# A change to a kernel

A Trainium2 kernel in raw Bass. Each change is traced through the code before it is run; then its result is given, and at the end why.

## The inputs

From the reference program:

~~~python
D_MODEL = 1024
BATCH = 1
SEQ = 256
DEPTH = 1
CHUNK = 64
RET_HEADS = 4
RET_HEAD_DIM = D_MODEL // 8
RET_WIDTH = RET_HEADS * RET_HEAD_DIM
POOL_WINDOWS = (2, 4, 8, 16)
POOL_GROUPS = len(POOL_WINDOWS)
POOL_GROUP_DIM = D_MODEL // 8
POOL_WIDTH = POOL_GROUPS * POOL_GROUP_DIM
MIX_WIDTH = RET_WIDTH + POOL_WIDTH
IN_WIDTH = 4 * RET_WIDTH + POOL_WIDTH
D_FF = ((8 * D_MODEL // 3 + 127) // 128) * 128
CONV_WIDTH = 3
ROPE_BASE = 10000.0
LN_EPS = 1e-5
RMS_EPS = 1e-6
DEEPNORM_ALPHA = (2.0 * DEPTH) ** 0.25
DEEPNORM_BETA = (8.0 * DEPTH) ** -0.25
Q_BLOCK = 128
HG_HEADS = 8
HG_DK = 128
HG_DV = D_MODEL // HG_HEADS
HG_KW = HG_HEADS * HG_DK
HG_VW = HG_HEADS * HG_DV
FOX_HEADS = 8
FOX_DH = 128
FOX_W = FOX_HEADS * FOX_DH
MEM_LEN = 256
MEM_HEADS = 4
MEM_DH = D_MODEL // MEM_HEADS
D_FF_2 = 2816
N_BRANCH = 2
EPS = 1e-6
IN_SPLITS = [HG_KW, HG_KW, HG_VW, HG_VW, FOX_W, FOX_W, FOX_W, FOX_HEADS, N_BRANCH * D_MODEL]
IN_COLS = sum(IN_SPLITS)
def setup_inputs(seed=0):
    out = dict(first_inputs(seed))
    for name, value in second_inputs(seed + 1).items():
        if name != "x":
            out[name + "_2"] = value
    return out
def setup_inputs(seed=0):
    import zlib
    import numpy as np
    out = dict(_drawn_inputs(seed))
    spreads = {}
    factors = {'conv_b': 8.0, 'b_gate_2': 8.0, 'ffn2_pre_g_2': 3.106, 'ffn2_post_g_2': 4.236}
    for name, (base, spread) in spreads.items():
        noise = np.random.default_rng([zlib.crc32(name.encode()), seed]).standard_normal(out[name].shape)
        drawn = base * np.exp(spread * noise) if base else spread * noise
        out[name] = __import__('jax').numpy.asarray(drawn.astype(out[name].dtype))
    for name, factor in factors.items():
        out[name] = (out[name] * factor).astype(out[name].dtype)
    return out
~~~

## The kernel

This version passes the check below. Parts that the changes do not touch are left out, as marked.

~~~python
from contextlib import ExitStack
import numpy as np
import concourse.bass as bass
from concourse import mybir
ALU = mybir.AluOpType
ACT = mybir.ActivationFunctionType
F32 = mybir.dt.float32
F32R = mybir.dt.float32r
BF16 = mybir.dt.bfloat16
U8 = mybir.dt.uint8
AX_X = mybir.AxisListType.X
P = 128
S = 256
TT = S // P
D = 1024
KC = D // P
NB = 512
RH = 4
FF = 2816
FC = FF // P
FB = FF // 256
CHUNK = 64
WIDTHS = (2, 4, 8, 16)
HH = 8
HALF = HH // 2
# ... lines 26 to 28 left out
SLOTS = 6
# ... lines 30 to 38 left out
BLOCKS = (("win1", 5), ("wout1", 2), ("up1", FB), ("down1", 0), ("upA", FB), ("downA", 0),
          ("win2", 18), ("brA", 2), ("brB", 2), ("mk", 2), ("wout2", 2), ("mva", 1), ("mq", 2), ("mvb", 1), ("mo", 2),
          ("upB", FB), ("downB", 0))
# ... lines 42 to 46 left out
FROWS = 32 + HH
# ... lines 48 to 50 left out
    _hf, _k = divmod(_n, len(HG_STEPS) // 2)
    HG_SLOT[8 + len(HG_STEPS) // 2 * _hf + _k].append(_n)
FOX_SLOT = {u: [] for u in range(36)}
for _n in range(HH + 2):
    FOX_SLOT[26 + _n].append(_n)
OA_SLOT = {30 + _g: _g for _g in range(4)}
def unit_starts():
    out, n = {}, 0
    for name, k in BLOCKS:
        out[name] = n
# ... lines 61 to 71 stand in the diff
    return out
MEM_ORDER = (("mqT", 0), ("mqT", 1), ("ms", 0), ("ms", 1), ("mp", 0), ("mp", 1), ("mqT", 2), ("mqT", 3),
             ("mo", 0), ("mo", 1), ("ms", 2), ("ms", 3), ("mp", 2), ("mp", 3), ("mo", 2), ("mo", 3))
def aux_plan():
    order, out, used = [], {}, [0] * 8
    def use(key, bank=None):
        n = len(order)
        bank = 4 + n % 4 if bank is None else bank
        order.append(key)
        out[key] = (n, bank, used[bank])
        used[bank] += 1
# ... lines 83 to 87 left out
    for what in "qk":
        for g in range(2):
            use(("rT" + what, g))
    for g in range(2):
        use(("poolT", g))
    for h in range(RH):
        use(("rscore", h))
    for g in range(2):
        use(("pooly", g))
    for tt in range(TT):
# ... lines 98 to 104 stand in the diff
    for j in range(FB):
        use(("hA", j), 4 + j % 2)
    splits("m2")
    for u in range(36):
        j, last = u // 2, u % 2 == 1
        if u == 3:
            use(("flog", 0))
        if u == 7:
            use(("flog", 1))
        if u >= 2 and last and WIN2[j - 1][0] in ("f", "q", "fq", "fk"):
# ... lines 115 to 137 left out
    for key in MEM_ORDER:
# ... lines 139 to 143 left out
HALVES = {"wout1": (1, 0), "mo": (0, 1)}
HALF_ORDER = {"wout1": ((1, 1), (0, 1), (0, 0), (1, 0)), "mo": ((0, 0), (1, 0), (0, 1), (1, 1))}
UNIT = unit_starts()
PAIR = pair_plan()
AUX = aux_plan()
NS = {name: TT * n for n, name in enumerate(NORMS)}
NS["mix_half"] = NS["ret0"]
def build(nc, dram, out_dram):
    ctx = ExitStack()
    with ctx:
        nc_sem = {}
        def sem(name):
            if name not in nc_sem:
                nc_sem[name] = ctx.enter_context(nc.semaphore(name))
            return nc_sem[name]
# ... lines 159 to 168 left out
        rest = place("rest", [P, SLOTS, 4 * NB], F32R, base)
        high = place("high", [P, SLOTS, 4 * NB], F32R, base + 48 * KB)
        x = place("x", [P, TT, D], F32, base + 96 * KB)
        y = place("y", [P, TT, D], F32, base + 104 * KB)
        xt_high = place("xt_high", [P, KC, S], F32R, base + 112 * KB)
        xt_rest = place("xt_rest", [P, KC, S], F32R, base + 120 * KB)
        gains = place("gains", [P, GSLOTS, D], F32, base + 128 * KB)
        at = base + 140 * KB
        small = {}
        for name, shape, dt in (
# ... lines 179 to 185 left out
            at = -(-marks[name][1] // 32) * 32
# ... lines 187 to 193 left out
        for name, shape, after in (("convw", [P, FC * 3], 0), ("convb", [P, FC], 288), ("pscale", [P, 4], 384),
                                   ("lbl", [P, 2, HH], 416), ("flb", [P, HH], 480), ("lb", [P, 4, HH], 512)):
# ... lines 196 to 201 left out
        gv = place("gv", [P, 2, TT, NB], F32, area + 44 * KB)
        conv = place("conv", [P, 2, 2, S], F32, area + 52 * KB)
        convs = place("convs", [P, 2, S], F32, area + 56 * KB)
# ... lines 205 to 272 left out
        ps = ctx.enter_context(nc.psum_tensor("ps", [P, 8, NB], F32))
        pair_of = [ps[:, 2 * n:2 * n + 2, :] for n in range(2)]
        unit_landed = [sem(f"unit_landed{n}") for n in range(SLOTS)]
        unit_high, unit_rest, unit_used = sem("unit_high"), sem("unit_rest"), sem("unit_used")
        pair_taken = [sem(f"pair_taken{n}") for n in range(2)]
        aux_done = sem("aux_done")
        aux_taken = [None] * 4 + [sem(f"aux_taken{n}") for n in range(4, 8)]
# ... lines 280 to 317 left out
        def taken(name, j):
            n, used = PAIR[name, j]
            return n, used + 1
        def filled(name, j):
            if name in HALVES:
                return UNIT[name] + 4
            if dict(BLOCKS)[name]:
                return UNIT[name] + 2 * j + 2
            return UNIT[name] + FB
        def gain_of(u):
            for n, name in enumerate(("upA", "upB")):
                if UNIT[name] <= u < UNIT[name] + 2 * FB:
                    half = (u - UNIT[name]) % 2
# ... lines 331 to 333 left out
        TILE_SIGNALS = (("wout1", 2), ("down1", 3), ("downA", 3), ("wout2", 1), ("mo", 2), ("downB", 3))
        def product_at(name, tt, n):
            before = sum(k for other, k in TILE_SIGNALS[:[o for o, _ in TILE_SIGNALS].index(name)])
# ... lines 337 to 345 left out
        def _(sync):
# ... lines 347 to 358 left out
            def load(u, parts):
                slot = u % SLOTS
# ... lines 361 to 413 left out
        def _(pool):
# ... lines 415 to 423 left out
            def rotate(j, dst):
                pool.wait_ge(pair_taken[j], taken("win1", j)[1])
# ... lines 426 to 447 left out
            for n, name in enumerate(GAINS):
# ... lines 449 to 452 left out
                if name == "mem_kv":
                    pool.wait_ge(aux_done, AUX["fo", HH - 1][0] + 1)
# ... lines 455 to 459 left out
        def _(pe):
            done = [0]
            def unit(u, products, between=None):
                slot = u % SLOTS
                pe.wait_ge(unit_rest, u + 1)
                for n, (sh, sr, c, out, first, last) in enumerate(products):
                    if between and n == len(products) // 2:
                        between()
                    wh, wr = high[:, slot, c:c + NB], rest[:, slot, c:c + NB]
                    pe.matmul(out, sh, wh, start=first, stop=False)
                    pe.matmul(out, sh, wr, start=False, stop=False)
                    mm = pe.matmul(out, sr, wh, start=False, stop=last)
                mm.then_inc(unit_used, 1)
            def chunk_products(name, j, half, tt, th=xt_high, tr=xt_rest):
# ... lines 474 to 477 left out
                at = HALVES.get(name, (0, 1))[half]
                return [(th[:, 4 * at + k, tt * P:(tt + 1) * P], tr[:, 4 * at + k, tt * P:(tt + 1) * P], k * NB,
                         pair_of[n][:, tt, :], half == 0 and k == 0, half == 1 and k == 3) for k in range(4)]
            def wait_pair(name, j):
                n, used = PAIR[name, j]
                if used:
                    pe.wait_ge(pair_taken[n], used)
# ... lines 485 to 489 left out
            def by_tiles(u, passes, before=None):
                for tt in range(TT):
                    for k, (n, products, signal) in enumerate(passes(tt)):
                        slot = (u + n) % SLOTS
                        if tt == 0:
                            pe.wait_ge(unit_rest, u + n + 1)
                        if before:
                            before(tt, k)
                        for sh, sr, c, out, first, last in products:
                            wh, wr = high[:, slot, c:c + NB], rest[:, slot, c:c + NB]
                            pe.matmul(out, sh, wh, start=first, stop=False)
                            pe.matmul(out, sh, wr, start=False, stop=False)
                            mm = pe.matmul(out, sr, wh, start=False, stop=last)
                        if signal:
                            mm.then_inc(signal, 1)
            def tile_transposes(key, src, ready, tt, parts=(0, 1)):
                for q in parts:
                    ready(tt, q)
                    transposes((key, 2 * tt + q), [src(tt, 4 * q + c) for c in range(4)])
            def first_units(name, key, src, ready):
                def before(tt, n):
# ... lines 511 to 513 left out
                    if n == 0:
                        tile_transposes(key, src, ready, tt, (1,))
                    if n < 2:
                        wait_taken((key, 2 * tt + n))
                    elif tt == 0:
                        tile_transposes(key, src, ready, 1, (0,))
                by_tiles(UNIT[name], lambda tt: [(n, chunk_products(name, n // 2, n % 2, tt), unit_used if tt else None)
                                                 for n in range(LEAD)], before)
# ... lines 522 to 525 left out
            def last_block(name, j):
                wait_pair(name, j)
                by_tiles(UNIT[name] + 2 * j, lambda tt: [(half, chunk_products(name, j, half, tt),
                                                          unit_used if tt else tile_done if half else None) for half in range(2)])
            def full_block(name, j, th=xt_high, tr=xt_rest):
                half_block(name, j, 0, th, tr)
                half_block(name, j, 1, th, tr)
            def down_products(kc, tt, n):
                return (ht_high[:, kc, tt * P:(tt + 1) * P], ht_rest[:, kc, tt * P:(tt + 1) * P],
                        (kc % 2) * 2 * NB + n * NB, pair_of[n][:, tt, :], kc == 0, kc == FC - 1)
            def down(name, i, then=None):
                if i == 0:
# ... lines 538 to 543 stand in the diff
                                wh, wr = high[:, UNIT[name] % SLOTS, c:c + NB], rest[:, UNIT[name] % SLOTS, c:c + NB]
                                pe.matmul(out, sh, wh, start=first, stop=False)
                                pe.matmul(out, sh, wr, start=False, stop=False)
                                mm = pe.matmul(out, sr, wh, start=False, stop=last)
                    mm.then_inc(unit_used, 1)
                elif i < FB - LEAD:
                    unit(UNIT[name] + i, [down_products(kc, tt, n) for kc in (2 * i, 2 * i + 1) for tt in range(TT) for n in range(2)])
                elif i == FB - 1:
                    start = FB - LEAD
                    def passes(tt):
                        for n in range(2):
                            for k in range(LEAD):
                                last = k == LEAD - 1
                                signal = unit_used if tt and n else tile_done if last else None
                                yield k, [down_products(kc, tt, n) for kc in (2 * (start + k), 2 * (start + k) + 1)], signal
                    def before(tt, k):
                        if then and tt == 1 and k == 2 * LEAD - 1:
                            then()
                    by_tiles(UNIT[name] + start, passes, before)
            def aux(key):
                n, bank, used = AUX[key]
                assert n == done[0], (key, n, done[0])
                done[0] += 1
                if used:
                    pe.wait_ge(aux_taken[bank], used)
                return ps[:, bank, :]
            def wait_taken(*keys):
                for key in keys:
                    _, bank, used = AUX[key]
                    pe.wait_ge(aux_taken[bank], used + 1)
            def transposes(key, sources, then=None):
                out = aux(key)
                for n, src in enumerate(sources):
                    mm = pe.transpose(out[:, n * P:(n + 1) * P], src, ident[:, :])
                mm.then_inc(aux_done, 1)
# ... lines 579 to 602 left out
            for tt in range(TT):
                for k, (sh, sr, c, out, first, last) in enumerate(chunk_products("win1", 0, 0, tt)):
                    if tt == 0:
                        pe.wait_ge(*((sem("lead_rest"), k + 1) if k < 3 else (unit_rest, 1)))
# ... lines 607 to 614 left out
                    wh, wr = high[:, 0, c:c + NB], rest[:, 0, c:c + NB]
                    pe.matmul(out, sh, wh, start=first, stop=False)
                    pe.matmul(out, sh, wr, start=False, stop=False)
                    mm = pe.matmul(out, sr, wh, start=False, stop=last)
            mm.then_inc(unit_used, 1)
            wait_taken(("x", 1), ("x", 3))
            tiles = [chunk_products("win1", 0, 1, tt) for tt in range(TT)]
            for k in range(4):
                pe.wait_ge(*((sem("lead_rest"), k + 4) if k < 3 else (unit_rest, 2)))
                for tt in range(TT):
                    sh, sr, c, out, first, last = tiles[tt][k]
                    wh, wr = high[:, 1, c:c + NB], rest[:, 1, c:c + NB]
                    pe.matmul(out, sh, wh, start=first, stop=False)
                    pe.matmul(out, sh, wr, start=False, stop=False)
                    mm = pe.matmul(out, sr, wh, start=False, stop=last)
            mm.then_inc(unit_used, 1)
# ... lines 631 to 639 left out
            pe.wait_ge(pair_taken[0], taken("win1", 2)[1])
            pe.wait_ge(consts1_landed, 16 * CONSTS1)
            for g in range(2):
                out = aux(("poolT", g))
                for c in range(2):
                    for tt in range(TT):
                        h = 2 * g + c
                        a, b = (0, P + WIDTHS[h]) if tt == 0 else (P, S)
                        mm = pe.matmul(out[:, c * S + a:c * S + b], rp[:, tt, h * P:(h + 1) * P],
                                       window[:, tt, h, a:b], start=(tt == 0), stop=(tt == TT - 1), skip_group_check=True)
                mm.then_inc(aux_done, 1)
# ... lines 651 to 659 left out
            for g in range(2):
                out = aux(("pooly", g))
                for c in range(2):
                    mm = pe.matmul(out[:, c * S:(c + 1) * S], wpool[:, 2 * g + c, :], pooled[:, 2 * g + c, :],
                                   start=True, stop=True)
                mm.then_inc(aux_done, 1)
            wait_taken(*(("rscore", h) for h in range(RH)))
            pe.wait_ge(pair_taken[1], taken("win1", 3)[1])
            for tt in range(TT):
                out = aux(("rout", tt))
                for h in range(RH):
                    o = out[:, h * P:(h + 1) * P]
                    v = [rv[:, t, h * P:(h + 1) * P] for t in range(TT)]
                    if tt == 0:
                        mm = pe.matmul(o, rsc[:, h, 0:P], v[0], start=True, stop=True)
                    else:
                        pe.matmul(o, rsc[:, h, P:S], v[0], start=True, stop=False)
                        mm = pe.matmul(o, rsc[:, h, S:S + P], v[1], start=False, stop=True)
                mm.then_inc(aux_done, 1)
# ... lines 679 to 687 left out
            def before(tt, k):
# ... lines 689 to 692 left out
            by_tiles(UNIT["wout1"] + 1, lambda tt: [(k, chunk_products("wout1", (0, 0, 1)[k], int(k > 0), tt),
                                                     unit_used if tt else tile_done if k else None) for k in range(3)], before)
            def f1_ready(tt, q):
                pe.wait_ge(x_ready, x_at("ln2", tt, q))
            def m2_ready(tt, q):
                pe.wait_ge(normed, normed_at("mix_pre", tt, q))
            def f2_ready(tt, q):
                pe.wait_ge(x_ready, x_at("mem_post", tt, q))
            def conv_transposes(j):
                pe.wait_ge(pair_taken[j % 2], taken("up1", j)[1])
# ... lines 703 to 717 stand in the diff
                first_units(u_name, key, from_x, ready)
                half_block(u_name, 1, 1)
                hidden_transposes(u_name, h_name, 0)
                for j in range(2, FB):
                    full_block(u_name, j)
                    hidden_transposes(u_name, h_name, j - 1)
                for i in range(FB):
                    if i == 2:
                        hidden_transposes(u_name, h_name, FB - 1)
                    wait_taken((h_name, i))
                    down(d_name, i, then)
            def hidden_transposes(u_name, h_name, j):
                n, count = taken(u_name, j)
                pe.wait_ge(pair_taken[n], count)
# ... lines 732 to 734 left out
            def fox_logits(part):
                if part == 0:
                    aux(("flog", 0))
                    pe.wait_ge(sem("wf_rest"), 1)
                out = ps[:, AUX["flog", 0][1], :]
                for kc in range(4 * part, 4 * part + 4):
                    for tt in range(TT):
                        xh, xr = xt_high[:, kc, tt * P:(tt + 1) * P], xt_rest[:, kc, tt * P:(tt + 1) * P]
                        o = out[:, 2 * tt * HH:2 * (tt + 1) * HH]
                        pe.matmul(o, xh, wf_parts[:, kc, :], start=(kc == 0 and tt == 0), stop=False, skip_group_check=True)
                        mm = pe.matmul(o[:, 0:HH], xr, wf_parts[:, kc, 0:HH], start=False,
                                       stop=(kc == KC - 1 and tt == TT - 1), skip_group_check=True)
                if part:
                    mm.then_inc(aux_done, 1)
            def levels(n):
# ... lines 750 to 753 left out
                if lv in LEVELS:
                    out = aux(("lv", hf, lv, 0))
                    for h in range(HALF):
                        for tt in range(TT):
# ... lines 758 to 761 left out
                            mm = pe.matmul(out[0:P - lv, c:c + P // 2], hqk[:, h, keys], q, start=True, stop=True)
                    mm.then_inc(aux_done, 1)
                    return
                for g in range(1 if lv else 2):
                    out = aux(("lv", hf, lv, g))
                    for c in range(4):
# ... lines 768 to 770 left out
                        if lv == 0:
                            mm = pe.matmul(o, hk[:, HALF * hf + h, t], hq[:, HALF * hf + h, t], start=True, stop=True)
                        else:
                            mm = pe.matmul(o, hqk[:, h, t], hqk[:, h, P:S] if tt is None else hqk[:, h, t],
                                           start=True, stop=True)
                    mm.then_inc(aux_done, 1)
            def level_outputs(hf):
                wait_taken(*(("lv", hf, v, g) for v in (0, *LEVELS, 128) for g in range(1 if v else 2)))
                for tt in range(TT):
                    out = aux(("hgo", hf, tt))
                    for h in range(HALF):
                        o = out[:, h * P:(h + 1) * P]
                        c = slice((HALF * hf + h) * P, (HALF * hf + h + 1) * P)
                        if tt == 0:
                            mm = pe.matmul(o, ha[:, h, 0:P], hi_[:, 0, c], start=True, stop=True)
                        else:
                            pe.matmul(o, ha[:, h, S:S + P], hi_[:, 0, c], start=True, stop=False)
                            mm = pe.matmul(o, ha[:, h, P:S], hi_[:, 1, c], start=False, stop=True)
                    mm.then_inc(aux_done, 1)
            def fox(n):
                if n < HH:
# ... lines 792 to 795 left out
                    for tt in range(TT):
                        o = out[:, 0:P] if tt == 0 else out[:, P:P + S]
                        w = (tt + 1) * P
                        mm = pe.matmul(o, fqT[:, n, tt * P:(tt + 1) * P], fkT[:, n, 0:w], start=False, stop=(tt == TT - 1))
                    mm.then_inc(aux_done, 1)
# ... lines 801 to 811 left out
            for u in range(36):
                j, half = divmod(u, 2)
# ... lines 814 to 822 left out
                if u == 7:
                    out = aux(("flog", 1))
                    pe.wait_ge(sem("flog_ready"), 2)
                    for tt in range(TT):
                        mm = pe.transpose(out[0:FROWS, tt * P:(tt + 1) * P], flogs[:, tt, :], ident[:, :])
                    mm.then_inc(aux_done, 1)
                if u >= 2 and half == 1 and WIN2[j - 1][0] in ("f", "q", "fq", "fk"):
                    n, count = taken("win2", j - 1)
                    pe.wait_ge(pair_taken[n], count)
# ... lines 832 to 865 left out
            pe.wait_ge(pair_taken[0], taken("mk", 0)[1])
            pe.wait_ge(pair_taken[1], taken("mk", 1)[1])
# ... lines 868 to 875 left out
            def mem_query_transposes(j):
                n, count = taken("mq", j)
                pe.wait_ge(pair_taken[n], count)
                for g in (2 * j, 2 * j + 1):
                    transposes(("mqT", g), [qstage[:, tt, c * P:(c + 1) * P] for c in (2 * g, 2 * g + 1) for tt in range(TT)])
            def mem_scores(h):
                wait_taken(("mqT", h))
                out = aux(("ms", h))
                for tt in range(TT):
                    for c in range(2):
                        mm = pe.matmul(out[:, tt * S:(tt + 1) * S], mqT[:, 2 * h + c, tt * P:(tt + 1) * P],
                                       mkT[:, 2 * h + c, :], start=(c == 0), stop=(c == 1))
                mm.then_inc(aux_done, 1)
# ... lines 889 to 891 left out
            def mem_outputs(h):
                wait_taken(("mp", h))
                out = aux(("mo", h))
                for c in range(2):
                    d = slice(h * S + c * P, h * S + (c + 1) * P)
                    for t in range(TT):
                        mm = pe.matmul(out[:, c * S:(c + 1) * S], mv[:, t, d], mpT[h % 2][:, t, :], start=(t == 0), stop=(t == TT - 1))
# ... lines 899 to 934 left out
        def _(act):
# ... lines 936 to 943 left out
            def split_to(n):
                while split[0] < min(n, UNIT["end"]):
                    u = split[0]
                    act.wait_ge(unit_landed[u % SLOTS], 32 * (u // SLOTS + (u % SLOTS > 1)))
                    if u >= SLOTS:
                        act.wait_ge(unit_used, u - SLOTS + 1)
                    c = slice(0, 4 * NB)
                    g = gain_of(u)
                    if g is None:
                        act.activation(high[:, u % SLOTS, c], raw[:, u % SLOTS, c], ACT.Copy).then_inc(unit_high, 1)
# ... lines 954 to 961 left out
            def aux(key):
                n, bank, _ = AUX[key]
                act.wait_ge(aux_done, n + 1)
                return ps[:, bank, :]
# ... lines 966 to 976 left out
            def take(key, dst, **how):
                _, bank, _ = AUX[key]
# ... lines 979 to 981 left out
                act.activation(dst, src, ACT.Copy, **how).then_inc(aux_taken[bank], 1)
            def block_values(name, j):
                act.wait_ge(unit_used, filled(name, j))
                return pair_of[taken(name, j)[0]]
            def take_block(name, j, dst, func=ACT.Copy, **how):
                n, _ = taken(name, j)
                act.activation(dst, block_values(name, j), func, **how).then_inc(pair_taken[n], 1)
# ... lines 989 to 1042 left out
            def lead_high(k):
# ... lines 1044 to 1046 left out
                act.activation(high[:, u, c], raw[:, u, c], ACT.Copy).then_inc(sem("lead_high") if n < 3 else unit_high, 1)
# ... lines 1048 to 1074 left out
            take_block("win1", 3, rv[:, :, :])
            split_to(UNIT["wout1"] + 3)
            for g in range(2):
                out = aux(("pooly", g))
# ... lines 1079 to 1083 left out
                ins.then_inc(aux_taken[AUX["pooly", g][1]], 1)
                settle()
                act.wait_ge(aux_taken[AUX["pooly", g][1]], AUX["pooly", g][2] + 1)
                act.activation(pool_high[:, 2 * g:2 * g + 2, :], pooly[:, 2 * g:2 * g + 2, :], ACT.Copy)\
                    .then_inc(sem("pool_high"), 1)
            for tt in range(TT):
                act.activation(rsq[:, tt, :], aux(("rout", tt)), ACT.Square, scale=P ** -0.5).then_inc(sem("ret_squares"), 1)
            act.wait_ge(sem("ret_sums"), TT)
            roots_of(sums[:, 0:TT * RH], "ret", 0, TT * RH, eps[:, 1:2])
            take_block("win1", 4, rg[:, :, :], ACT.Silu)
            split_to(UNIT["up1"] + 1)
            for tt in range(TT):
                group_to_high(("mixr", tt), xt_high[:, 0:4, tt * P:(tt + 1) * P])
            split_to(UNIT["up1"] + LEAD)
            root_table()
            layer_root("ln1", 0)
            tile_groups("x1", 0)
# ... lines 1101 to 1123 stand in the diff
                up1_block(j)
            split_to(UNIT["down1"] + 5)
            conv_values(FB - 1)
            split_to(UNIT["upA"] + LEAD)
            root_table()
            layer_root("ln2", 0)
            tile_groups("f1", 0)
            layer_root("ln2", 1)
            tile_groups("f1", 1)
            scales = [0]
            def ffn(u_name, d_name, h_name, pre, after, following):
# ... lines 1135 to 1150 left out
                for j in range(FB):
                    up_block(j)
                split_to(UNIT[d_name] + 5)
                hidden_high(FB - 1)
# ... lines 1155 to 1171 left out
            def scaled(name, j, dst, func=ACT.Copy, factor="mix_pre", signal=None):
# ... lines 1173 to 1178 left out
                ins.then_inc(signal or pair_taken[taken(name, j)[0]], 1)
            def fox_log_sigmoids():
                act.wait_ge(aux_taken[AUX["flog", 0][1]], AUX["flog", 0][2] + 1)
# ... lines 1182 to 1202 left out
            for u in range(36):
                split_to(UNIT["win2"] + u + 5)
                j, half = divmod(u, 2)
# ... lines 1206 to 1227 left out
                if half:
# ... lines 1229 to 1242 left out
                    else:
                        g = j - 14
                        act.wait_ge(pair_taken[j % 2], taken("win2", j)[1])
                        d = gate[g // 2][:, :, c]
                        act.activation(d, d, ACT.Tanh, scale=0.5).then_inc(sem("gate_tanh"), 1)
                for n in HG_SLOT[u]:
# ... lines 1249 to 1252 left out
                    if n == len(HG_STEPS) - 1:
                        def src(tt):
                            for key in (("hgo", a, b) for a in range(2) for b in range(TT)):
                                act.wait_ge(aux_taken[AUX[key][1]], AUX[key][2] + 1)
# ... lines 1257 to 1262 left out
                for n in FOX_SLOT[u]:
                    if 1 <= n < HH + 1:
                        take(("fp", n - 1), fpT[:, (n - 1) % 2, :])
                    if n < HH:
                        act.wait_ge(sem("fox_max"), TT * (n + 1))
                        _, bank, _ = AUX["fs", n]
# ... lines 1269 to 1274 left out
                        ins.then_inc(aux_taken[bank], 1)
            split_to(UNIT["brA"] + 4)
            act.wait_ge(unit_used, UNIT["brA"])
            for g in range(4):
                k = slice(2 * g, 2 * g + 2)
                for h in (2 * g, 2 * g + 1):
                    act.wait_ge(aux_taken[AUX["fo", h][1]], AUX["fo", h][2] + 1)
                act.activation(xt_high[:, k, :], fo[:, k, :], ACT.Copy).then_inc(sem("fo_high"), 1)
# ... lines 1283 to 1316 left out
            def exponentials(h):
                act.wait_ge(sem("mem_max"), h + 1)
                _, bank, _ = AUX["ms", h]
# ... lines 1320 to 1370 left out
        def _(vec):
# ... lines 1372 to 1379 left out
            def split_to(n):
                while split[0] < min(n, UNIT["end"]):
                    u = split[0]
                    slot = u % SLOTS
# ... lines 1384 to 1386 left out
                    if g is None:
                        vec.tensor_tensor(rest[:, slot, c], raw[:, slot, c], high[:, slot, c].bitcast(F32),
                                          ALU.subtract).then_inc(unit_rest, 1)
                    else:
                        for q in range(4):
                            c = slice(q * NB, (q + 1) * NB)
                            ins = vec.scalar_tensor_tensor(rest[:, slot, c], raw[:, slot, c], g[:, q:q + 1],
# ... lines 1394 to 1396 left out
                        ins.then_inc(unit_rest, 1)
                    split[0] += 1
            def aux(key):
                n, bank, _ = AUX[key]
                vec.wait_ge(aux_done, n + 1)
                return ps[:, bank, :]
            def took(key, ins):
                ins.then_inc(aux_taken[AUX[key][1]], 1)
            def group_to_rest(key, dst_high, dst_rest):
                _, bank, _ = AUX[key]
# ... lines 1407 to 1409 left out
                vec.tensor_tensor(dst_rest, src, dst_high.bitcast(F32), ALU.subtract).then_inc(aux_taken[bank], 1)
            def tile_groups(name, tt, th=xt_high, tr=xt_rest, halves_=(0, 1)):
                for q in halves_:
                    at = (slice(None), slice(4 * q, 4 * q + 4), slice(tt * P, (tt + 1) * P))
# ... lines 1414 to 1417 left out
            def block_values(name, j):
                vec.wait_ge(unit_used, filled(name, j))
                return pair_of[taken(name, j)[0]]
            def took_block(name, j, ins):
                ins.then_inc(pair_taken[taken(name, j)[0]], 1)
# ... lines 1423 to 1445 left out
            def post_norm(name, scale, tt, following=None):
                half_scaled(name, scale, tt, 1)
                r = recip_roots(name, tt)
                if tt == 1:
                    for n in range(2):
                        vec.sem_inc(pair_taken[n], 1)
# ... lines 1452 to 1456 left out
            def mix_post_norm(tt):
                r, g = recip_roots("mix_post", tt), gain("mix_post")
                for n, c in enumerate(halves_of):
# ... lines 1460 to 1462 left out
                    else:
                        ins = vec.scalar_tensor_tensor(y[:, tt, c], pair_of[n][:, tt, :], r, g[:, c], ALU.mult, ALU.mult)
# ... lines 1465 to 1467 left out
                        else:
                            ins.then_inc(pair_taken[n], 1)
                            vec.wait_ge(pair_taken[n], PAIR["wout2", n][1] + 1)
# ... lines 1471 to 1473 left out
            def fox_scale(h):
                _, bank, used = AUX["fs", h]
                vec.wait_ge(aux_taken[bank], used + 1)
# ... lines 1477 to 1482 left out
            def half_stats(product, tt, n):
                c = slice(n * NB, (n + 1) * NB)
                vec.wait_ge(*product_at(product, tt, n))
                ins = vec.scalar_tensor_tensor(y[:, tt, c], x[:, tt, c], ALPHA, pair_of[n][:, tt, :], ALU.mult, ALU.add)
# ... lines 1487 to 1489 left out
                else:
                    ins.then_inc(pair_taken[n], 1)
                    vec.wait_ge(pair_taken[n], PAIR[product, n][1] + 1)
# ... lines 1493 to 1505 left out
            def lead_rest(k):
# ... lines 1507 to 1509 left out
                vec.tensor_tensor(rest[:, u, c], raw[:, u, c], high[:, u, c].bitcast(F32), ALU.subtract)\
                    .then_inc(sem("lead_rest") if n < 3 else unit_rest, 1)
# ... lines 1512 to 1526 left out
            for h in range(RH):
                src = aux(("rscore", h))
                took(("rscore", h), vec.tensor_tensor(rsc[:, h, :], src[:, 0:384], decay[:, h, :], ALU.mult))
# ... lines 1530 to 1540 left out
            for tt in range(TT):
                r4 = recips[:, RH * tt:RH * tt + RH].unsqueeze(2).to_broadcast([P, RH, P])
                o = rout[:, tt, :]
                took(("rout", tt), vec.tensor_tensor(o.rearrange("p (h d) -> p h d", h=RH),
                                                     aux(("rout", tt)).rearrange("p (h d) -> p h d", h=RH), r4, ALU.mult))
                vec.wait_ge(aux_taken[AUX["rout", tt][1]], AUX["rout", tt][2] + 1)
                vec.wait_ge(pair_taken[0], taken("win1", 4)[1])
                vec.tensor_tensor(o, o, rg[:, tt, :], ALU.mult).then_inc(sem("ret_ready"), 1)
            split_to(UNIT["wout1"] + 4)
            for tt in range(TT):
                at = (slice(None), slice(0, 4), slice(tt * P, (tt + 1) * P))
                group_to_rest(("mixr", tt), xt_high[at], xt_rest[at])
            split_to(UNIT["up1"] + LEAD)
            half_stats("wout1", 0, 0)
            half_stats("wout1", 0, 1)
            layer_norm("ln1", 0)
            tile_groups("x1", 0, halves_=(0,))
            half_stats("wout1", 1, 0)
            tile_groups("x1", 0, halves_=(1,))
            half_stats("wout1", 1, 1)
# ... lines 1561 to 1568 stand in the diff
                        d = conv[:, j % 2, c, back:S]
# ... lines 1570 to 1583 stand in the diff
                                  ALU.subtract).then_inc(sem("ffn_rest"), 1)
            def up1_block(j):
                split_to(UNIT["up1"] + 2 * j + 5)
                if j:
                    conv_values(j - 1)
            for j in range(FB):
                up1_block(j)
            split_to(UNIT["down1"] + 5)
            conv_values(FB - 1)
            split_to(UNIT["upA"] + 2)
            half_stats("down1", 0, 0)
            split_to(UNIT["upA"] + LEAD)
            half_stats("down1", 0, 1)
            layer_norm("ln2", 0)
            tile_groups("f1", 0, halves_=(0,))
            half_stats("down1", 1, 0)
            tile_groups("f1", 0, halves_=(1,))
            half_stats("down1", 1, 1)
            layer_norm("ln2", 1)
            tile_groups("f1", 1)
            def ffn(u_name, d_name, h_name, pre, following):
# ... lines 1605 to 1614 left out
                def up_block(j):
                    split_to(UNIT[u_name] + 2 * j + 5)
                    values = block_values(u_name, j)[:, :, 256:NB]
                    for tt in range(TT):
                        silus[0] += 1
                        vec.wait_ge(sem("silu_done"), silus[0])
                        ins = vec.scalar_tensor_tensor(hid[:, j % 2, tt, :], values[:, tt, :], recips[:, c + tt:c + tt + 1],
# ... lines 1622 to 1675 left out
            def diff(n):
# ... lines 1677 to 1679 left out
                if lv == 128:
# ... lines 1681 to 1686 left out
                    ins = vec.tensor_tensor(he[:, :, P + CHUNK:S], b[:, :, P + CHUNK:S], last(b[:, :, P + CHUNK - 1]), ALU.add)
                else:
# ... lines 1689 to 1692 left out
                    ins = vec.tensor_tensor(e[:, :, 0:w], b[:, :, 0:w], ref, ALU.subtract)
# ... lines 1694 to 1705 left out
            def place_scores(n):
# ... lines 1707 to 1712 left out
                if lv:
# ... lines 1714 to 1718 left out
                    vec.wait_ge(aux_taken[AUX["lv", hf, lv, 0][1]], AUX["lv", hf, lv, 0][2] + 1)
# ... lines 1720 to 1729 left out
                for g in range(2):
                    vec.wait_ge(aux_taken[AUX["lv", hf, 0, g][1]], AUX["lv", hf, 0, g][2] + 1)
            def fox_log_sigmoids():
# ... lines 1733 to 1738 left out
                for tt in range(TT):
                    ins = vec.scalar_tensor_tensor(flog[:, tt, :], z[:, tt, 1, :], factor[tt], flog[:, tt, :], ALU.mult, ALU.add)
# ... lines 1741 to 1743 left out
                vec.wait_ge(aux_taken[AUX["flog", 0][1]], AUX["flog", 0][2] + 1)
                step(vec.tensor_scalar(flmin[:, :, :], flog[:, :, :], 0.0, None, ALU.min))
                settle()
            for u in range(36):
                for n in HG_SLOT[u]:
                    hf, lv = HG_STEPS[n]
                    if lv == 0:
                        for g in range(2):
                            key = ("qT", 2 * hf + g)
                            vec.wait_ge(aux_taken[AUX[key][1]], AUX[key][2] + 1)
# ... lines 1754 to 1783 left out
                j, half = divmod(u, 2)
# ... lines 1785 to 1823 left out
                if half:
# ... lines 1825 to 1830 left out
                    elif what == "gate":
                        g = (j - 14) // 2
                        bias, values = gain(f"gate{g}")[:, c], block_values("win2", j)
                        for tt in range(TT):
                            ins = vec.scalar_tensor_tensor(gate[g][:, tt, c], values[:, tt, :], factor[tt], bias, ALU.mult, ALU.add)
# ... lines 1836 to 1864 left out
                if u in OA_SLOT:
                    tt, q = divmod(OA_SLOT[u], 2)
                    at = (slice(None), slice(4 * q, 4 * q + 4), slice(tt * P, (tt + 1) * P))
# ... lines 1868 to 1921 left out
            def normalise(h):
                _, bank, used = AUX["ms", h]
# ... lines 1924 to 2008 left out
    for name, src in _VECTORS.items():
# ... lines 2010 to 2028 left out
~~~

## The check

Each version is built for the chip and then run in the instruction-level simulator with its race detector on. The run must end, and the outputs must be finite and agree with the reference within bounds. A version can fail by a data race, a semaphore race, a deadlock, NaN or inf, wrong values, a read of memory that it has not written, or a refusal by the build. The simulator fills memory that was never written with NaN and refuses most reads of bytes that still belong to an earlier tile.

## Change 1, to the kernel above

~~~diff
--- before.py
+++ after.py
@@ -61,11 +61,13 @@
         n += 2 * k if k else FB
     out["end"] = n
     return out
+TOKEN_UP1 = 2
+UP1_BANKS = {2: 4, 3: 2, 4: 0, 5: 4, 6: 6, 7: 2, 8: 0, 9: 4, 10: 6}
 PAIR_START = {"mq": 1, "mvb": 1}
 def pair_plan():
     out, used = {}, [0, 0]
     for name, k in BLOCKS:
-        for j in range(k or 2):
+        for j in range(TOKEN_UP1 if name == "up1" else k or 2):
             pair = (j + PAIR_START.get(name, 0)) % 2
             out[name, j] = (pair, used[pair])
             used[pair] += 1
@@ -98,7 +100,7 @@
         use(("rout", tt))
     splits("mixr", 2)
     splits("x1")
-    for j in range(FB):
+    for j in range(TOKEN_UP1):
         use(("convg", j), 6)
         use(("convv", j), 7)
     splits("f1")
@@ -538,6 +540,8 @@
                     pe.wait_ge(unit_rest, UNIT[name] + 1)
                     for n in (1, 0):
                         wait_pair(name, n)
+                        if name == "down1":
+                            wait_conv_done(max(j for j in UP1_BANKS if UP1_BANKS[j] == 2 * n))
                         for kc in range(2):
                             for tt in range(TT):
                                 sh, sr, c, out, first, last = down_products(kc, tt, n)
@@ -703,15 +707,40 @@
                 for key, off in ((("convg", j), 256), (("convv", j), 0)):
                     transposes(key, [gv[:, j % 2, tt, off + c * P:off + (c + 1) * P]
                                      for c in range(2) for tt in range(TT)])
+            def wait_conv_done(j):
+                pe.wait_ge(sem("conv_done"), j - TOKEN_UP1 + 1)
+            def feature_half(j, half):
+                u = UNIT["up1"] + 2 * j + half
+                slot, bank = u % SLOTS, UP1_BANKS[j]
+                before = max((i for i in UP1_BANKS if i < j and UP1_BANKS[i] == bank), default=None)
+                if half == 0:
+                    if before is not None:
+                        wait_conv_done(before)
+                    elif bank < 4:
+                        pe.wait_ge(pair_taken[bank // 2], taken("up1", bank // 2)[1])
+                    elif bank == 6:
+                        wait_taken(*((key, i) for i in range(TOKEN_UP1) for key in ("convg", "convv")))
+                pe.wait_ge(unit_rest, u + 1)
+                for k in range(4):
+                    th, tr = xt_high[:, 4 * half + k, :], xt_rest[:, 4 * half + k, :]
+                    for g in range(2):
+                        for c in range(2):
+                            at = k * NB + g * 256 + c * P
+                            wh, wr = high[:, slot, at:at + P], rest[:, slot, at:at + P]
+                            out = ps[:, bank + g, c * S:(c + 1) * S]
+                            pe.matmul(out, wh, th, start=(half == 0 and k == 0 and c == 0), stop=False, skip_group_check=True)
+                            pe.matmul(out, wr, th, start=False, stop=False, skip_group_check=True)
+                            mm = pe.matmul(out, wh, tr, start=False, stop=(half == 1 and k == 3 and c == 1), skip_group_check=True)
+                mm.then_inc(unit_used, 1)
             first_units("up1", "x1", from_x, x1_ready)
             half_block("up1", 1, 1)
             conv_transposes(0)
-            for j in range(2, FB):
-                full_block("up1", j)
-                conv_transposes(j - 1)
+            for j in range(TOKEN_UP1, FB):
+                feature_half(j, 0)
+                if j == TOKEN_UP1:
+                    conv_transposes(1)
+                feature_half(j, 1)
             for i in range(FB):
-                if i == 2:
-                    conv_transposes(FB - 1)
                 pe.wait_ge(sem("ffn_rest"), i + 1)
                 down("down1", i, lambda: tile_transposes("f1", from_x, f1_ready, 0, (0,)))
             def ffn(u_name, d_name, h_name, key, ready, then=None):
@@ -1101,23 +1130,30 @@
             layer_root("ln1", 1)
             tile_groups("x1", 1)
             def conv_values(j):
-                out = aux(("convg", j))
-                if j >= 2:
+                if j < TOKEN_UP1:
+                    out = aux(("convg", j))
+                else:
+                    act.wait_ge(unit_used, filled("up1", j))
+                    out = ps[:, UP1_BANKS[j] + 1, :]
                     act.wait_ge(sem("ffn_rest"), j - 1)
                 for c in range(2):
                     f = 2 * j + c
                     act.activation(conv[:, j % 2, c, :], out[:, c * S:(c + 1) * S], ACT.Identity,
                                    scale=small["convw"][:, 3 * f + 2:3 * f + 3],
                                    bias=small["convb"][:, f:f + 1]).then_inc(sem("conv_last"), 1)
-                act.wait_ge(aux_taken[6], AUX["convg", j][2] + 1)
+                act.wait_ge(*((aux_taken[6], AUX["convg", j][2] + 1) if j < TOKEN_UP1 else (sem("conv_taps"), j - TOKEN_UP1 + 1)))
                 act.activation(convs[:, :, :], conv[:, j % 2, :, :], ACT.Silu).then_inc(sem("conv_silu"), 1)
-                act.wait_ge(aux_taken[7], AUX["convv", j][2] + 1)
+                if j < TOKEN_UP1:
+                    act.wait_ge(aux_taken[7], AUX["convv", j][2] + 1)
+                else:
+                    act.wait_ge(sem("conv_done"), j - TOKEN_UP1 + 1)
                 act.activation(ht_high[:, 2 * j:2 * j + 2, :], conv[:, j % 2, :, :], ACT.Copy)\
                     .then_inc(sem("ffn_high"), 1)
             act.wait_ge(consts1_landed, 16 * CONSTS1)
             def up1_block(j):
                 split_to(UNIT["up1"] + 2 * j + 5)
-                take_block("up1", j, gv[:, j % 2, :, :])
+                if j < TOKEN_UP1:
+                    take_block("up1", j, gv[:, j % 2, :, :])
                 if j:
                     conv_values(j - 1)
             for j in range(FB):
@@ -1561,8 +1597,8 @@
             layer_norm("ln1", 1)
             tile_groups("x1", 1)
             def conv_values(j):
-                src = aux(("convg", j)).rearrange("p (c s) -> p c s", c=2)
-                val = ps[:, 7, :].rearrange("p (c s) -> p c s", c=2)
+                val, src = ((ps[:, UP1_BANKS[j] + g, :] if j >= TOKEN_UP1 else ps[:, 7 - g, :]).rearrange("p (c s) -> p c s", c=2)
+                            for g in range(2))
                 vec.wait_ge(sem("conv_last"), 2 * j + 2)
                 for tap, back in ((1, 1), (0, 2)):
                     for c in range(2):
@@ -1570,14 +1606,22 @@
                         ins = vec.scalar_tensor_tensor(d, src[:, c, 0:S - back], small["convw"][:, 3 * (2 * j + c) + tap:3 * (2 * j + c) + tap + 1],
                                                        d, ALU.mult, ALU.add)
                         if (tap, c) == (0, 1):
-                            took(("convg", j), ins)
+                            if j < TOKEN_UP1:
+                                took(("convg", j), ins)
+                            else:
+                                ins.then_inc(sem("conv_taps"), 1)
                         else:
                             step(ins)
                     if tap == 1:
                         settle()
                 vec.wait_ge(sem("conv_silu"), j + 1)
-                aux(("convv", j))
-                took(("convv", j), vec.tensor_tensor(conv[:, j % 2, :, :], convs[:, :, :], val, ALU.mult))
+                if j < TOKEN_UP1:
+                    aux(("convv", j))
+                ins = vec.tensor_tensor(conv[:, j % 2, :, :], convs[:, :, :], val, ALU.mult)
+                if j < TOKEN_UP1:
+                    took(("convv", j), ins)
+                else:
+                    ins.then_inc(sem("conv_done"), 1)
                 vec.wait_ge(sem("ffn_high"), j + 1)
                 k = slice(2 * j, 2 * j + 2)
                 vec.tensor_tensor(ht_rest[:, k, :], conv[:, j % 2, :, :], ht_high[:, k, :].bitcast(F32),
~~~

### Trace

1. Inventory, in diff order.
 - Constants: `TOKEN_UP1 = 2`, `UP1_BANKS` (pairs of PSUM banks), and `pair_plan` with two "up1" entries instead of 11.
 - `aux_plan`: convg/convv (banks 6, 7) only for j = 0, 1.
 - PE `down`: adds `wait_conv_done` per pair for "down1".
 - PE: new `wait_conv_done` and `feature_half`; a new loop order; `conv_transposes(FB - 1)` gone.
 - ACT `conv_values`: source bank, `conv_taps`, `conv_done`. `up1_block` takes only j < 2.
 - Vector `conv_values`: source and value banks, `conv_taps`, `conv_done`.

2. Pair plan. FB = 2816/256 = 11. "up1" now books pair 0 once and pair 1 once. ACT increments `pair_taken` through `take_block` only for j < 2. So the two booked takes match two increments. down1 has k = 0, hence two entries, on pairs 0 and 1, and its waits use the recomputed counts. The printed users read PAIR or `taken` and follow it.

3. Aux plan. Eighteen entries vanish, so later default banks `4 + n % 4` move by 18 mod 4 = 2. Does any reader keep an old bank? The printed readers use `AUX[key][1]`; the one literal, `ps[:, 7, :]`, becomes `7 - g` for j < 2, where banks 7 and 6 are still explicit. hA has explicit banks 4 and 5, and `used[bank]` counts explicit and default uses together. Lines 115 to 137 are left out; nothing printed contradicts the counts.

4. Operand shapes in `feature_half`. Stationary `wh` is [128, 128] at `k*512 + g*256 + c*128`; moving `th` is [128, 256] F32R. The output is `ps[:, bank+g, c*256:(c+1)*256]`: 128 features by 256 tokens, inside one 2 KiB bank. Since out = lhsT.T @ rhs, rows are features, the layout the old transposes gave. Old convg took columns 256 and up, convv columns 0 and up; now bank+1 holds gate and bank+0 holds value. ACT reads `UP1_BANKS[j] + 1`; the generator yields val at g = 0 and src at g = 1. They agree. Row chunk `4*half + k` matches `chunk_products`, since up1 is not in HALVES. The three products are high·high, rest·high and high·rest, as before.

5. Accumulation bits. In each bank the first matmul is c = 0, k = 0, half = 0 with start. Per the Trainium skill's PSUM page this clears the bits of the whole bank on the written quadrants. c = 1 then arrives with start False and clear bits, so it overwrites and later adds. No second start enters the bank in the block. Stop appears only for c = 1; `skip_group_check=True` is on all three, and flog already has a started region whose stop lies on other columns.

6. First trips of banks. j = 2 uses banks 4, 5 with no explicit bank wait. Who last used them? The x1 groups: `first_units` runs `wait_taken((key, 2 * tt + n))` for all four groups, and each aux use had waited for its predecessor in that bank. Each take is the vector subtraction that reads the high copy, so ACT's read is also before it. convg/convv 0 sit in 6, 7. Closed. j = 3, banks 2, 3: waits `pair_taken[1]` for up1 block 1. j = 4, banks 0, 1: waits `pair_taken[0]`. j = 6, banks 6, 7: waits for all four token keys.

7. Reuse. j = 5 waits for block 2: `conv_done >= 1`. j = 7 for 3: 2. j = 8 for 4: 3. j = 9: the maximum of {2, 5} is 5: 4. j = 10 for 6: 5. The vector increments `conv_done` once per j >= 2, at the product that reads the value bank. The gate bank's vector taps precede it on that queue, and ACT's gate read precedes the taps through `conv_last >= 2j+2`. All reads are covered.

8. Are moving operands ready for both token tiles? `feature_half` reads all 256 tokens. The four x1 takes waited for in `first_units` cover both tiles, high and rest.

9. Vector lost `aux(("convg", j))` and has no `unit_used` wait for j >= 2. Could it read a bank early? It waits `conv_last >= 2j+2`. ACT increments that only after `aux` (j < 2) or `unit_used >= UNIT+2j+2`. PE increments `unit_used` on the last matmul of the block, and matmuls complete in program order, so both banks are written. For j < 2 the vector's convv wait is kept.

10. ACT side. `conv[:, j % 2]` is overwritten at j after `ffn_rest >= j - 1`, set by block j-2's last reader; this wait stays for j >= 2. Silu waits `conv_taps >= j-1`, one increment per block, at the same instruction as the old take. The Copy waits `conv_done >= j-1`, which also protects `convs` before the next Silu. At j = 2 the preceding guard is `aux_taken[7]` of block 1. Each new semaphore has one incrementing engine.

11. Deadlock, first trips. PE at units +4, +5 needs `unit_rest` +5, +6; the vector splits to +5 in block 0 and to +7 in block 1. Between them `conv_transposes(1)` needs `pair_taken[1]` and the takes of convg/convv 0. ACT block 1 splits to +7 (needs `unit_used` +1), takes pair 1 (needs +4, already issued) and runs `conv_values(0)`. None needs unit +4.

12. Middle. PE j = 5 needs `conv_done >= 1`, made in vector block 3 after a split to +11. Its unit +10 needs `unit_used` +5, while PE can reach +10 used by j = 4. PE j = 7 needs 2, made in block 4: split to +13 needs `unit_used` +7, and its data needs +8. Both are behind PE.

13. Last. PE j = 10 needs 5, made in block 7: split to +19 needs `unit_used` +13. Unit +21 needs `unit_rest` +22, made in block 9's split to +23, needing +17. The final split to down1+5 = +27 needs +21, that is, unit +20 finished. `conv_values(10)` needs +22, which PE reaches before down1. No cycle.

14. down1. i = 0 writes pair 1 first: the maximum of {3, 7} gives `conv_done >= 6`; pair 0: the maximum of {4, 8} gives 7. Blocks 7 and 8 are processed without down1. f1 transposes enter banks 4 to 7 inside `down(10)` or later, after `ffn_rest >= 11`, which follows every `conv_done`. So blocks 9 and 10 are finished there although `aux` does not count them.

15. Vector operand rules: each tap and each product has one PSUM tensor input and writes SBUF. gv is written and transposed only for j = 0, 1, in separate halves.

16. Forecast: no fault follows from the printed lines. The riskiest access is block 2's unguarded write of banks 4 and 5, closed by the four x1 takes in `first_units`. The remaining doubt is a left-out reader tied to an old bank or an old up1 key.

Verdict before the run: it passes the check (chance of passing: 88 in 100).

### Result

The version passed the check. It also gave the right result on a Trainium2 chip.

## Why change 1 passed

A near version failed with a data race:

~~~text
PsumBankConflict: PSUM bank conflict (core 0): DVE READ(ps) and the earlier PE WRITE(ps) both use PSUM bank 7, partitions 0-31, and nothing orders them: the earlier instruction is PE instruction #538 and engine DVE is only synchronized with PE instructions through #534.
Prior Instruction I-1395 :  PE Matmult out=[dt.float32@ps_set+3968:[[4096, 128], [1, 128]]] in=[dt.float32@ident_57_set:[[128, 128], [1, 128]], dt.float32@gv_83_set+640:[[2048, 128], [1, 128]]] start_tensor_calc=True stop_tensor_calc=True is_transpose=True tile_size=(128, 128) tile_position=(0, 0)  update:S[aux_done]++1
[cut]
~~~

From that version to this one:

~~~diff
--- before.py
+++ after.py
@@ -1142,5 +1142,5 @@
                                    scale=small["convw"][:, 3 * f + 2:3 * f + 3],
                                    bias=small["convb"][:, f:f + 1]).then_inc(sem("conv_last"), 1)
-                act.wait_ge(sem("conv_taps"), j + 1)
+                act.wait_ge(*((aux_taken[6], AUX["convg", j][2] + 1) if j < TOKEN_UP1 else (sem("conv_taps"), j - TOKEN_UP1 + 1)))
                 act.activation(convs[:, :, :], conv[:, j % 2, :, :], ACT.Silu).then_inc(sem("conv_silu"), 1)
                 if j < TOKEN_UP1:
@@ -1607,5 +1607,8 @@
                                                        d, ALU.mult, ALU.add)
                         if (tap, c) == (0, 1):
-                            ins.then_inc(sem("conv_taps"), 1)
+                            if j < TOKEN_UP1:
+                                took(("convg", j), ins)
+                            else:
+                                ins.then_inc(sem("conv_taps"), 1)
                         else:
                             step(ins)
@@ -1613,4 +1616,6 @@
                         settle()
                 vec.wait_ge(sem("conv_silu"), j + 1)
+                if j < TOKEN_UP1:
+                    aux(("convv", j))
                 ins = vec.tensor_tensor(conv[:, j % 2, :, :], convs[:, :, :], val, ALU.mult)
                 if j < TOKEN_UP1:
~~~

The easiest place to break is the vector's read of bank 7 for j = 0 and 1. There the value columns are still transposed by PE after the gate columns. The vector's wait on `conv_last` only proves that ACT's `aux(("convg", j))` wait was met, which is one `aux_done` count before convv. The kept `aux(("convv", j))` supplies the missing wait.

The near version went from `conv_silu` straight to the product that reads `val`. The other lines that differ return the gate bank's take to `aux_taken[6]` for j < 2; they do not order this read after the convv transposes. Its message names a DVE read and a PE transpose in bank 7. The output offset 3968 is 7 × 512 + 384, and the input offset 640 in `gv` is tt = 1, c = 1 of half 0. That is the last convv transpose of block 0, #538. DVE was synchronized through #534, which is four transposes earlier and so likely the last one of convg.

The rule is the message's "nothing orders them" on one bank. The Trainium skill's PSUM page gives the same demand: two engines on one bank and quadrant must be ordered.

For j >= 2 no such wait is needed. ACT waits for `filled("up1", j)` before the work that raises `conv_last`. PE raises that `unit_used` count on the block's last matmul, after both banks are written.

The trace in hindsight. The forecast was right. Step 9 decided it: it asked whether the vector could read a bank early, and closed j < 2 with the kept convv wait and j >= 2 with `conv_last` behind `unit_used`. The near run shows that the first half of that answer carries weight. Steps 3 and 6 rested partly on left-out lines: the `aux_plan` entries in lines 115 to 137, left-out readers, and the body of `splits`, which sets the banks of the x1 groups. The simulator pass settles the doubt about stale bank numbers and old up1 keys as far as the check can see. The right result on the chip is a separate fact.

To carry over. When some trips of a loop move from two separately signalled PSUM fills to one joint fill, check for each kind of trip that the reader's wait covers the later-written bank, not only the first.
